# A change to a kernel

A Trainium2 kernel in Tile for eight cores. Each change is traced through the code before it is run; then its result is given, and at the end why.

## The inputs

From the reference program:

~~~python
D_MODEL = 1024
BATCH = 1
SEQ = 256
DEPTH = 2
HEAD_DIM = 64
FOX_HEADS = 8
SB_HEADS = 8
DIFF_HEADS = 4
DIFF_VDIM = 2 * HEAD_DIM
FOX_WIDTH = FOX_HEADS * HEAD_DIM
SB_WIDTH = SB_HEADS * HEAD_DIM
DIFF_QK_WIDTH = DIFF_HEADS * 2 * HEAD_DIM
DIFF_V_WIDTH = DIFF_HEADS * DIFF_VDIM
BRANCH_WIDTH = 512
N_BRANCHES = 3
Q_BLOCK = 128
FFN_DIM = 3584
N_EXPERTS = 8
TOP_K = 2
RMS_EPS = 1e-6
ALIBI_MAX_BIAS = 8.0
N_DENSE = (DEPTH + 1) // 2
N_MOE = DEPTH // 2
SPLIT_SIZES = (FOX_WIDTH, FOX_WIDTH, FOX_WIDTH, FOX_HEADS,
               SB_WIDTH, SB_WIDTH, SB_WIDTH,
               DIFF_QK_WIDTH, DIFF_QK_WIDTH, DIFF_V_WIDTH,
               N_BRANCHES * D_MODEL)
IN_DIM = sum(SPLIT_SIZES)
kernel_name = 'hybrid_fox_stickbreak_diffattn_moe_block'
_drawn_inputs = setup_float32
def setup_float32(seed: int = 0) -> dict:
    key = jax.random.key(0)
    ks = jax.random.split(key, 20)
    f32 = jnp.float32
    def nrm(k, shape, s):
        return jax.random.normal(k, shape, f32) * s
    return {
        'x': nrm(ks[0], (BATCH, SEQ, D_MODEL), 1.0),
        'c': nrm(ks[1], (BATCH, D_MODEL), 1.0),
        'w_ada': nrm(ks[2], (DEPTH, 2, D_MODEL, 3 * D_MODEL), D_MODEL ** -0.5),
        'b_ada': nrm(ks[3], (DEPTH, 2, 3 * D_MODEL), 0.01),
        'norm_g': 1.0 + nrm(ks[4], (DEPTH, 4, D_MODEL), 0.02),
        'w_in': nrm(ks[5], (DEPTH, D_MODEL, IN_DIM), D_MODEL ** -0.5),
        'fox_f_bias': 2.0 + nrm(ks[6], (DEPTH, FOX_HEADS), 0.5),
        'diff_lambda': nrm(ks[7], (DEPTH, 4, HEAD_DIM), 0.1),
        'diff_subln_g': 1.0 + nrm(ks[8], (DEPTH, DIFF_VDIM), 0.02),
        'w_branch': nrm(ks[9], (DEPTH, N_BRANCHES, BRANCH_WIDTH, D_MODEL), BRANCH_WIDTH ** -0.5),
        'w_out': nrm(ks[10], (DEPTH, D_MODEL, D_MODEL), D_MODEL ** -0.5),
        'ffn_w_gate': nrm(ks[11], (N_DENSE, D_MODEL, FFN_DIM), D_MODEL ** -0.5),
        'ffn_w_up': nrm(ks[12], (N_DENSE, D_MODEL, FFN_DIM), D_MODEL ** -0.5),
        'ffn_w_down': nrm(ks[13], (N_DENSE, FFN_DIM, D_MODEL), FFN_DIM ** -0.5),
        'moe_router': nrm(ks[14], (N_MOE, D_MODEL, N_EXPERTS), D_MODEL ** -0.5),
        'moe_w_gate': nrm(ks[15], (N_MOE, N_EXPERTS, D_MODEL, FFN_DIM), D_MODEL ** -0.5),
        'moe_w_up': nrm(ks[16], (N_MOE, N_EXPERTS, D_MODEL, FFN_DIM), D_MODEL ** -0.5),
        'moe_w_down': nrm(ks[17], (N_MOE, N_EXPERTS, FFN_DIM, D_MODEL), FFN_DIM ** -0.5),
    }
def setup_float32(seed=0):
    import zlib
    import numpy as np
    out = dict(_drawn_inputs(seed))
    spreads = {}
    factors = {}
    for name, (base, spread) in spreads.items():
        noise = np.random.default_rng([zlib.crc32(name.encode()), seed]).standard_normal(out[name].shape)
        drawn = base * np.exp(spread * noise) if base else spread * noise
        out[name] = __import__('jax').numpy.asarray(drawn.astype(out[name].dtype))
    for name, factor in factors.items():
        out[name] = (out[name] * factor).astype(out[name].dtype)
    return out
def setup_inputs():
    return {k: jnp.asarray(v).astype(jnp.bfloat16) for k, v in setup_float32(0).items()}
~~~

## The kernel

This version passes the check below. Parts that the changes do not touch are left out, as marked.

~~~python
import math
from concourse import mybir
import concourse.bass as bass
from concourse.masks import make_identity
from concourse.dve_ops import TENSOR_MUL_SAT
BF = mybir.dt.bfloat16
HF = mybir.dt.float16
F32 = mybir.dt.float32
AF = mybir.ActivationFunctionType
OP = mybir.AluOpType
AX = mybir.AxisListType
C8 = ("core_a", "core_b", "hbm")
G = [list(range(8))]
D = 1024
S = 256
NEG = -60000.0
FMAX = 3.4028234663852886e38
I32 = mybir.dt.int32
U32 = mybir.dt.uint32
ET = mybir.EngineType
def input_shard_spec():
    return {
# ... lines 23 to 33 left out
def kernel(tc, ins, outs):
# ... lines 35 to 39 left out
    HOLDS = [(115, ('y', 2)), (125, ('h', 1, 0)), (104, ('o', 1)), (83, ('h', 0, 1)), (73, ('y', 1)), (31, ('o', 0)), (41, ('y', 0)), (51, ('h', 0, 0))]
    LIMIT = 3.3
    def wload(o, i):
# ... lines 43 to 48 left out
        for q in range(len(last) - 1, -1, -1):
            if tot + last[q][1] > LIMIT:
                tc.add_manual_dep(ins_.ins, last[q][0].ins.name,
# ... lines 52 to 54 left out
        if last:
            tc.add_manual_dep(ins_.ins, last[-1][0].ins.name,
# ... lines 57 to 60 left out
    def hold(n, name):
        tc.add_manual_dep(last[n][0].ins, marks[name].ins.name,
                          mybir.DependencyInfo(mybir.DependencyClass.Sync, mybir.DependencyReason.DATA), reason="hold")
    def after(a, b):
        tc.add_manual_dep(a.ins, b.ins.name,
                          mybir.DependencyInfo(mybir.DependencyClass.NoSync, mybir.DependencyReason.DATA), reason="order")
    PE, ACT, DVE = nc.tensor, nc.scalar, nc.vector
    WA, WB, WX, WT, WR = 8, 10, (0, 3, 2), 2, 2
    act = ACT.activation
    def table(f):
        ACT.preload_act_table(f)
    def exp_table():
        ACT.preload_act_table_set("natural_log_exp_and_others")
    with tc.sbuf_pool(name="const", bufs=1) as cp, tc.sbuf_pool(name="wgt", bufs=1) as wp, \
# ... lines 75 to 78 left out
        crow = cp.tile([8, 128], BF, name="crow")
        ACT.dma_start(out=crow[:], in_=ins["c"].rearrange("o (k p) -> (o k) p", p=128))
        prow = cp.tile([128, 128], BF, name="prow")
# ... lines 82 to 85 left out
        dlam = sp.tile([4, 128], BF, name="dlam")
        rout = cp.tile([128, 8, 8], BF, name="rout")
        x_sb = ap.tile([128, 2, D], BF, name="x_sb", tag="yr")
        wload(x_sb[:, 0], ins["x"][0].rearrange("(t p) d -> p t d", p=128)[:, 0])
        def slot(nm):
            return wp.tile([128, 12032], BF, name=nm, tag="big", bufs=6)
        wada = {}
        slots = {n: slot(n) for n in ("adas", "mix0", "ffnf", "mix1", "ffnm0", "ffnm1")}
        adas = slots["adas"]
        wada00 = ap.tile([128, 3072], BF, name="wada00", tag="gm")
        def load_ada(l, h):
            i = 2 * l + h - 1
            t = (adas[:, 3072 * i:3072 * i + 3072] if i >= 0 else wada00[:]).rearrange("p (k f) -> p k f", k=8)
            src = ins["w_ada"][l, h].rearrange("(k p) f -> p k f", p=128)
            for q in range(4):
                wload(t[:, 2 * q:2 * q + 2], src[:, 2 * q:2 * q + 2])
            wada[l, h] = t
# ... lines 103 to 105 left out
        xo = ap.tile([32, D], BF, name="xo", tag="at")
        fb = cp.tile([128, 2], BF, name="fb")
        identb = cp.tile([128, 128], BF, name="identb")
        make_identity(nc, identb[:])
        ident = cp.tile([128, 128], HF, name="ident")
        make_identity(nc, ident[:])
        def const(name, dt, v, n=128):
            t = cp.tile([128, n], dt, name=name)
            DVE.memset(t[:], v)
            return t
        def sel(t, step, op, fill, base, cm):
            nc.gpsimd.affine_select(out=t[:], in_=t[:], pattern=[[step, t.shape[-1]]], compare_op=op, fill=fill, base=base, channel_multiplier=cm)
        eps = const("eps", F32, 1e-6, 1)
        ones = const("ones", HF, 1.0)
        oneD = const("oneD", BF, 1.0 / D)
# ... lines 121 to 127 left out
        big = ap.tile([128, 384], F32, name="big", tag="az")
        DVE.memset(big[:], 0.0)
        sgs = [ap.tile([128, 256], BF, name=f"sgs{i}") for i in range(2)]
        ats = [ap.tile([128, 256], BF, name=f"ats{i}") for i in range(5)]
# ... lines 132 to 136 left out
        sl = ap.tile([128, 4, 256], F32, name="sl", tag="oe")
# ... lines 138 to 143 left out
        iota = cp.tile([128, 512], HF, name="iota")
        nc.gpsimd.iota(iota[:], pattern=[[1, 512]], base=1, channel_multiplier=0, allow_small_or_imprecise_dtypes=True)
        iota8 = cp.tile([128, 8], F32, name="iota8")
        nc.gpsimd.iota(iota8[:], pattern=[[1, 8]], base=0, channel_multiplier=0, allow_small_or_imprecise_dtypes=True)
        def warm(n, bank=0, on=None):
            if n:
                on = iotaz[:] if on is None else on
                w = 1
                for d in on.shape[1:]:
                    w *= d
                t = pp.tile([128, 512], F32, name="warm", tag=f"bank{bank}")
                for _ in range(n):
                    PE.matmul(t[:, 0:w], ident[:], on, start=True, stop=True)
        W = {}
        def load_mixer(l):
            wi = ins["w_in"][l].rearrange("(k p) f -> p k f", p=128)
            hdp = pid_sp // 2
            sl_ = slots[f"mix{l}"]
            o = [0]
            def part(n, k):
                o[0] += n
                return sl_[:, o[0] - n:o[0]].rearrange("p (k f) -> p k f", k=k)
            t2 = part(3072, 8)
            t1 = part(3072, 8)
            t3 = [part(1024, 8) for _ in range(3)]
            tb = part(1024, 8)
            tb2 = part(512, 4)
            to = part(1024, 1)[:, 0, :]
            tf = part(8, 8)
            def dpart(j, b):
                for q in range(2):
                    wload(t2[:, 4 * q:4 * q + 4, 128 * j:128 * j + 128], wi[:, 4 * q:4 * q + 4, bass.ds(hdp * 128 + b, 128)])
            def hpart(j, b):
                wload(t1[:, :, 64 * j:64 * j + 64], wi[:, :, bass.ds(pid_sp * 64 + b, 64)])
            dpart(0, 3080)
            dpart(1, 3592)
            wload(tf, wi[:, :, bass.ds(pid_sp + 1536, 1)])
            if l == 0:
                for i in range(2):
                    nc.sync.dma_start(out=fb[:, i:i + 1], in_=ins["fox_f_bias"][i, bass.ds(pid_sp, 1)].unsqueeze(0).broadcast_to([128, 1]))
            for j, b in enumerate([0, 1544, 512, 2056]):
                hpart(j, b)
            dpart(2, 4104)
            hpart(4, 1024)
            hpart(5, 2568)
            for j in range(3):
                for q in range(2):
                    wload(t3[j][:, 4 * q:4 * q + 4, :], wi[:, 4 * q:4 * q + 4, bass.ds(pid_sp * 128 + 4616 + 1024 * j, 128)])
            wload(tb[0:64], ins["w_branch"][l, 0].rearrange("(r p) f -> p r f", p=64))
            wload(tb[64:128], ins["w_branch"][l, 1].rearrange("(r p) f -> p r f", p=64))
            wload(tb2, ins["w_branch"][l, 2].rearrange("(r p) f -> p r f", p=128))
            wload(to, ins["w_out"][l])
            W[l] = (t1, t2, tf, t3, tb, tb2, to)
        def gw(t, k, j, f):
            return t[:, k, 512 * j + 128 * f:512 * j + min(128 * f + 128, 448)]
        def load_ffn(gsrc, usrc, dsrc, e=None):
            nm = "f" if e is None else f"m{e}"
            sl_ = slots.pop(f"ffn{nm}", None) or slot(f"ffn{nm}")
            t = sl_[:, 0:7680].rearrange("p (k f) -> p k f", k=8)
            g = gsrc.rearrange("(k p) f -> p k f", p=128)
            u = usrc.rearrange("(k p) f -> p k f", p=128)
            for q in range(4):
                wload(t[:, 2 * q:2 * q + 2, 0:448], g[:, 2 * q:2 * q + 2, :])
                wload(t[:, 2 * q:2 * q + 2, 512:960], u[:, 2 * q:2 * q + 2, :])
            d = sl_[:, 7680:7680 + 4096].rearrange("p (k f) -> p k f", k=4)
            ds_ = dsrc[0:384].rearrange("(k p) f -> p k f", p=128)
            for q in range(3):
                wload(d[:, q:q + 1, :], ds_[:, q:q + 1, :])
            d = [d[:, q, :] for q in range(4)]
            if e is not None and e % 2:
                d[3] = shared[0]
            shared[0] = d[3]
            p0 = 0 if e is not None and e % 2 == 0 else 64
            wload(d[3][p0:p0 + 64, :], dsrc[384:448, :])
            return t, d
# ... lines 219 to 225 left out
        pc_ = pp.tile([128, 1024], BF, name="ppar", tag="bank5")
        PE.transpose(pc_[:, 0:8], crow[:], identb[0:8, 0:8])
        c_sb = cp.tile([128, 8], F32, name="c_sb")
# ... lines 229 to 231 left out
        cs = cp.tile([128, 8], F32, name="cs")
# ... lines 233 to 236 left out
        csil = cp.tile([128, 8, 2], BF, name="csil")
        DVE.tensor_copy(csil[:, :, 0], cs[:])
        DVE.tensor_tensor(csil[:, :, 1], cs[:], csil[:, :, 0], op=OP.subtract)
        ppar2 = pp.tile([128, 1024], BF, name="ppar2", tag="bank6")
        PE.transpose(ppar2[:, 0:128], prow[:], identb[:])
        par = cp.tile([128, 128], F32, name="par")
# ... lines 243 to 246 left out
        identf = cp.tile([8, 8], F32, name="identf")
        DVE.tensor_copy(identf[:], ident[0:8, 0:8])
        iotaz = cp.tile([128, 512], BF, name="iotaz")
        DVE.memset(iotaz[:], 0.0)
        def ada_mm(ps, i, l, h):
            w = wada[l, h]
            for t in range(3):
                for k in range(8):
                    PE.matmul(ps[:, 6 * i + 2 * t:6 * i + 2 * t + 2], w[:, k, 128 * t:128 * t + 128], csil[:, k, :], start=(k == 0), stop=(k == 7))
        def exchange(*parts):
            dsts = [p[0] for p in parts]
            with tc.collective(replica_groups=G, shared_outs=dsts, sems=len(parts)) as cc:
                sems = list(cc.sems)
                inc = [cc.remote_dma_broadcast_einops(d, s_, remote_sem=r, **{kind: pat}) for (d, s_, kind, pat), r in zip(parts, sems)]
                for d, r, n in zip(dsts, sems, inc):
                    cc.wait_inc(r, n, acquire=[d])
        def gather(dst, src, pattern):
            exchange((dst, src, "repeat", pattern))
        mods = {}
        ss = cp.tile([128, 2], F32, name="ss")
        rs0 = cp.tile([128, 2], F32, name="rs0")
        junk = ap.tile([128, D], F32, name="junk", tag="hev", bufs=2)
        xh = ap.tile([128, 2, D], HF, name="xh", tag="yb")
        def x_hat(t):
            act(junk[:], x_sb[:, t, :], AF.Square, accum_out=ss[:, t:t + 1])
            act(rs0[:, t:t + 1], ss[:, t:t + 1], AF.Ln, scale=1.0 / D, bias=eps[:])
            act(rs0[:, t:t + 1], rs0[:, t:t + 1], AF.Exp, scale=-0.5)
            DVE.tensor_scalar_mul(xh[:, t, :], x_sb[:, t, :], rs0[:, t:t + 1])
        x_hat(0)
        psa = pp.tile([128, 512], F32, name="ada00", tag="bank7")
        ada_mm(psa, 0, 0, 0)
        ar = cp.tile([128, 3], F32, name="adar00")
        DVE.tensor_reduce(ar[:], psa[:, 0:6].rearrange("p (t a) -> p t a", a=2), axis=AX.X, op=OP.add)
        m0 = cp.tile([128, 3], F32, name="m0")
        DVE.tensor_tensor(m0[:], ar[:], bada[:, 0, :], op=OP.add)
        M0 = cp.tile([128, 24], F32, name="M0")
        gather(M0[:].rearrange("p (r t) -> p r t", t=3), m0[:], "R p t -> S p R t")
        mods[0, 0] = M0[:]
        nlam = cp.tile([128, 2], F32, name="nlam")
        pr = sp.tile([4, 64], F32, name="pr")
        DVE.tensor_tensor(pr[:], dlam[:, 0:64], dlam[:, 64:128], op=OP.mult)
        s2 = sp.tile([4, 1], F32, name="s2")
        DVE.tensor_reduce(s2[:], pr[:], axis=AX.X, op=OP.add)
        s2b = sp.tile([4, 128], F32, name="s2b")
# ... lines 291 to 293 left out
        XB = [0, 0, 0, 0, 1, 1, 1, 2]
        pxt = [pp.tile([128, 4, 256], HF, name=f"xt{b}", tag=f"bank{[0, 1, 3][b]}") for b in range(3)]
# ... lines 296 to 299 left out
        pla = pp.tile([128, 512], F32, name="pla", tag="bank6")
# ... lines 301 to 304 left out
        def prep(l, h):
            m = mods[l, h]
            A = cp.tile([128, 8], F32, name=f"A{l}{h}")
            DVE.tensor_scalar_add(A[:], m[:, 8:16], 1.0)
            DVE.tensor_tensor(A[:], A[:], gall[:, l, 2 * h, :], op=OP.mult)
            GG = cp.tile([128, 8], F32, name=f"GG{l}{h}")
            DVE.tensor_tensor(GG[:], m[:, 16:24], gall[:, l, 2 * h + 1, :], op=OP.mult)
            return A, m[:, 0:8], GG
        mp = {(0, 0): prep(0, 0)}
        hT = ap.tile([128, 8, S], HF, name="hT0", tag="hev", bufs=2)
        A, B, _ = mp[0, 0]
        for k in range(8):
            src = pxt[XB[k]][:, k % 4, :]
            if XB[k] != 1:
                DVE.tensor_scalar(hT[:, k, :], src, A[:, k:k + 1], B[:, k:k + 1], op0=OP.mult, op1=OP.add)
            else:
                act(hT[:, k, :], src, AF.Identity, scale=A[:, k:k + 1], bias=B[:, k:k + 1])
        lam4 = sp.tile([128, 4], F32, name="lam4")
        DVE.tensor_copy(lam4[:], pla[:, 0:4])
        for l in range(2):
            DVE.scalar_tensor_tensor(nlam[:, l:l + 1], lam4[:, 2 * l + 1:2 * l + 2], -(0.8 - 0.6 * math.exp(-0.3 * l)), lam4[:, 2 * l:2 * l + 1], op0=OP.add, op1=OP.subtract)
        mb = cp.tile([128, 256], HF, name="mb")
        DVE.tensor_tensor(mb[:], big[:, bass.ds(128 - half * 128, 256)], sl[:].rearrange("p a b -> p (a b)")[:, bass.ds(hd * 256, 256)], op=OP.add)
        nfb = cp.tile([128, 2], F32, name="nfb")
        xT = cp.tile([128, 8, 32], F32, name="xT")
        sxx = cp.tile([128, 32], F32, name="sxx")
        msm = cp.tile([128, 3, 3], F32, name="msm")
        M3 = cp.tile([128, 3, 24], F32, name="M3")
        rout32 = cp.tile([128, 8, 8], F32, name="rout32")
        rB = cp.tile([8, 1], F32, name="rB")
        def small_setup():
            pt = pp.tile([128, 1024], BF, name="xot", tag="bank6")
            for k in range(8):
                PE.transpose(pt[:, 32 * k:32 * k + 32], xo[:, 128 * k:128 * k + 128], identb[0:32, 0:32])
            DVE.tensor_copy(xT[:].rearrange("p k t -> p (k t)"), pt[:, 0:256])
            own_squares()
            DVE.tensor_copy(rout32[:], rout[:])
        sqx = []
        def own_squares():
            sq = sp.tile([128, 8, 32], BF, name="sqx", tag="vd")
            sqx.append(sq[:])
            act(sq[:], xT[:], AF.Square)
            st = pp.tile([128, 512], F32, name="stx", tag="bank7")
            for k in range(8):
                PE.matmul(st[:, 0:32], oneD[:], sq[:, k, :], start=(k == 0), stop=(k == 7))
            DVE.tensor_copy(sxx[:], st[:, 0:32])
        LM = [(0, 1), (1, 0), (1, 1)]
        def later_mods(*which):
            n = len(which)
            a = LM.index(which[0])
            ps = pp.tile([128, 512], F32, name="adas", tag=f"bank{7 if n == 1 else 6}")
            for i, (l, h) in enumerate(which):
                ada_mm(ps, i, l, h)
            r = cp.tile([128, 3 * n], F32, name=f"adarr{n}")
            def finish():
                DVE.tensor_reduce(r[:], ps[:, 0:6 * n].rearrange("p (t a) -> p t a", a=2), axis=AX.X, op=OP.add)
                DVE.tensor_tensor(msm[:, a:a + n, :].rearrange("p a t -> p (a t)"), r[:], bada[:, 1 + a:1 + a + n, :].rearrange("p a t -> p (a t)"), op=OP.add)
            MM = cp.tile([128, 8, 3 * n], F32, name=f"MM{n}")
            def prepare():
                DVE.tensor_copy(M3[:, a:a + n, :].rearrange("p a (r t) -> p a r t", t=3), MM[:].rearrange("p r (a t) -> p a r t", t=3))
                for i, w in enumerate(which):
                    mods[w] = M3[:, a + i, :]
                    mp[w] = prep(*w)
            return finish, prepare, (MM[:], msm[:, a:a + n, :].rearrange("p a t -> p (a t)"), "repeat", "R p t -> S p R t")
        def router_shift():
            prb = pp.tile([128, 512], F32, name="prb", tag="bank6")
            for k in range(8):
                PE.matmul(prb[0:8, 0:1], rout32[:, k, :], M3[:, 2, k:k + 1], start=(k == 0), stop=(k == 7))
            DVE.tensor_copy(rB[:], prb[0:8, 0:1])
        def bk(v):
            return v.unsqueeze(2).broadcast_to([128, 8, 32])
        def bt(v):
            return v.unsqueeze(1).broadcast_to([128, 8, 32])
        def rsqrt_ms(o, i):
            act(o, i, AF.Ln, bias=eps[:])
            act(o, o, AF.Exp, scale=-0.5)
        H2 = [slice(0, 4), slice(4, 8)]
        def bh(v):
            return v.unsqueeze(1).broadcast_to([128, 4, 32])
        def bkh(v, c):
            return v[:, c].unsqueeze(2).broadcast_to([128, 4, 32])
        def chain(yps, l, h, nxt, pre=None, mods2=None, warms=(0, 0)):
            sqy = sp.tile([128, 8, 32], BF, name="sqy", tag="kT")
            yg = sp.tile([128, 8, 32], F32, name="yg")
            xy = sp.tile([128, 8, 32], BF, name="xy", tag="dk")
            st = pp.tile([128, 512], F32, name="st", tag="bank7")
            for i, c in enumerate(H2):
                act(sqy[:, c], yps[i], AF.Square)
                if nxt is not None:
                    DVE.tensor_tensor(xy[:, c], yps[i], pre[1][:, c], op=OP.mult)
                if nxt is None or i == 0:
                    DVE.tensor_tensor(yg[:, c], yps[i], bkh(mp[l, h][2], c), op=OP.mult)
            for k in range(8):
                PE.matmul(st[:, 0:32], oneD[:], sqy[:, k, :], start=(k == 0), stop=(k == 7))
            r = sp.tile([128, 32], F32, name="rstd")
            if nxt is None:
                rsqrt_ms(r[:], st[:, 0:32])
                DVE.tensor_tensor(yg[:], yg[:], bt(r[:]), op=OP.mult)
                xb = sp.tile([128, 8, 32], BF, name="xb", tag="dk")
                DVE.tensor_tensor(xb[:], xT[:], yg[:], op=OP.add)
                return xb
            rsqrt_ms(r[:], st[:, 0:32])
            st2 = pp.tile([128, 512], F32, name="st2", tag="bank1")
            for k in range(8):
                PE.matmul(st2[:, 32:64], pre[0][:, k, :], sqy[:, k, :], start=(k == 0), stop=(k == 7))
            for k in range(8):
                PE.matmul(st2[:, 64:96], twoD[:], xy[:, k, :], start=(k == 0), stop=(k == 7))
            if mods2 is not None:
                extra = mods2()
            warm(WB if nxt != (1, 1) else 4)
            q = sp.tile([128, 32], F32, name="qs")
            q2 = sp.tile([128, 32], F32, name="qs2")
            DVE.tensor_scalar_add(q[:], st[:, 0:32], eps[:])
            DVE.reciprocal(q[:], q[:])
            DVE.tensor_tensor(yg[:, H2[1]], yps[1], bkh(mp[l, h][2], H2[1]), op=OP.mult)
            DVE.tensor_tensor(q[:], st2[:, 32:64], q[:], op=OP.mult)
            xa = sp.tile([128, 8, 32], F32, name="xa")
            ya_ = sp.tile([128, 8, 32], F32, name="yga")
            A, B, _ = mp[nxt]
            DVE.tensor_tensor(q[:], q[:], sxx[:], op=OP.add)
            DVE.tensor_tensor(q2[:], st2[:, 64:96], r[:], op=OP.mult)
            DVE.tensor_tensor(q[:], q[:], q2[:], op=OP.add)
            r2 = sp.tile([128, 32], F32, name="rstd2")
            DVE.tensor_tensor(xa[:], xT[:], bk(A[:]), op=OP.mult)
            DVE.tensor_tensor(ya_[:], yg[:], bk(A[:]), op=OP.mult)
            rsqrt_ms(r2[:], q[:])
            DVE.tensor_tensor(ya_[:], ya_[:], bt(r[:]), op=OP.mult)
            DVE.tensor_tensor(xa[:], xa[:], ya_[:], op=OP.add)
            lga = None
            if nxt == (1, 1):
                pl = pp.tile([128, 512], F32, name="pl", tag="bank6")
                for k in range(8):
                    PE.matmul(pl[0:8, 0:32], rout32[:, k, :], xa[:, k, :], start=(k == 0), stop=(k == 7))
            hx = sp.tile([128, 8, 32], F32, name="hx", tag="yga")
            DVE.tensor_tensor(hx[:], xa[:], bt(r2[:]), op=OP.mult)
            hm = sp.tile([128, 8, 32], HF, name="hm", tag="vs")
            marks["h", l, h] = DVE.tensor_tensor(hm[:], hx[:], bk(B), op=OP.add)
            if nxt == (1, 1):
                lgo = sp.tile([8, 32], F32, name="lgo")
                DVE.tensor_tensor(lgo[:], pl[0:8, 0:32], r2[0:8, :], op=OP.mult)
                DVE.tensor_scalar_add(lgo[:], lgo[:], rB[:])
            ev = ap.tile([128, 8, S], HF, name="hev", tag="hev", bufs=2)
            parts = [(ev[:].rearrange("p k (r t) -> p k r t", t=32), hm[:], "repeat", "R p k t -> S p k R t")]
            if nxt == (1, 1):
                lga = sp.tile([8, 8, 32], F32, name="lga")
                parts.insert(0, (lga[:], lgo[:], "repeat", "R p t -> S p R t"))
            if mods2 is not None:
                parts.append(extra[2])
                extra[0]()
            exchange(*parts)
            DVE.tensor_tensor(yg[:], yg[:], bt(r[:]), op=OP.mult)
            DVE.tensor_tensor(xT[:], xT[:], yg[:], op=OP.add)
            if nxt == (1, 1):
                return ev, lga
            warm(warms[0], on=hm[:])
            own_squares()
            warm(warms[1], on=sqx[-1])
            return ev, (extra[1] if mods2 is not None else None)
        def reduce_y(yacc, between=None, warms=0, wbank=0, mark=None, of=None):
            yb = ap.tile([128, 2, 8, 128], HF, name="yb")
            for i in range(4):
                eng = DVE.tensor_copy if i % 2 == 0 else ACT.copy
                m_ = eng(yb[:, i // 2].rearrange("p s (k t) -> p k s t", t=32)[:, 2 * (i % 2):2 * (i % 2) + 2], yacc[i][:].rearrange("p (k s t) -> p k s t", k=2, t=32))
            marks["y", mark] = m_
            if mark is None:
                exp_table()
            yr = ap.tile([128, 2, 8, 128], HF, name="yr")
            parts = [(yr[:, c], yb[:, c], "rearrange", "R p S f -> S p R f") for c in range(2)]
            res = None
            if between is not None:
                fin, res, part = between()
                fin()
                parts.append(part)
            exchange(*parts)
            if between is not None:
                small_setup()
            pre = None
            if of is not None:
                GG = mp[of][2]
                g2 = sp.tile([128, 8], F32, name="g2")
                DVE.scalar_tensor_tensor(g2[:], GG[:], 1.0 / D, GG[:], op0=OP.mult, op1=OP.mult)
                xg = sp.tile([128, 8, 32], F32, name="xg", tag="nsf")
                DVE.tensor_tensor(xg[:], xT[:], bk(GG[:]), op=OP.mult)
                gt = ap.tile([128, 8, 128], BF, name="gt", tag="hev", bufs=2)
                DVE.tensor_copy(gt[:], g2[:].unsqueeze(2).broadcast_to([128, 8, 128]))
                pre = (gt, xg)
            warm(warms, bank=wbank)
            py = [pp.tile([128, 512], F32, name="pyr", tag=f"bank{6 - c}") for c in range(2)]
            for c in range(2):
                for r in range(8):
                    PE.matmul(py[c][:, 0:128], ident[:], yr[:, c, r, :], start=(r == 0), stop=(r == 7))
            if between is not None:
                res()
            return [p[:, 0:128].rearrange("p (k t) -> p k t", t=32) for p in py], pre
        def accs():
            return [pp.tile([128, 512], F32, name=f"yacc{i}", tag=f"bank{2 + i}") for i in range(4)]
        def mixer(l, hT):
            t1, t2, tf, t3, tb, tb2, to = W[l]
            lam_init = 0.8 - 0.6 * math.exp(-0.3 * l)
            def bank(b, name, dt=F32):
                return pp.tile([128, 512 if dt == F32 else 1024], dt, name=name, tag=f"bank{b}")
            def acc(o, lhs, rhs):
                for k in range(8):
                    PE.matmul(o, lhs(k), rhs(k), start=(k == 0), stop=(k == 7))
            def mm(o, a, b, start=False, stop=False):
                PE.matmul(o, a, b, start=start, stop=stop, skip_group_check=True)
            def hk(k):
                return hT[:, k, :]
            pf = bank(7, "pf")
            pd = bank(2, "pd")
            acc(pd[:, 0:256], lambda k: t2[:, k, 0:128], hk)
            acc(pd[:, 256:512], lambda k: t2[:, k, 128:256], hk)
            dq = sp.tile([128, 128], HF, name="dq")
            DVE.tensor_scalar_mul(dq[:], pd[:, bass.ds(half * 128, 128)], 0.125)
            dk = sp.tile([128, 256], HF, name="dk")
            ACT.copy(dk[:], pd[:, 256:512])
            for t in range(2):
                acc(pf[:, t:t + 1], lambda k: hT[:, k, 128 * t:128 * t + 128], lambda k: tf[:, k, :])
            DVE.tensor_scalar_mul(nfb[:, l:l + 1], fb[:, l:l + 1], -1.0)
            f1 = sp.tile([128, 2], F32, name="f1")
            DVE.tensor_scalar(f1[:], pf[:, 0:2], -1.0, nfb[:, l:l + 1], op0=OP.mult, op1=OP.add)
            f2 = sp.tile([128, 2], F32, name="f2")
            act(f2[:], f1[:], AF.Abs)
            act(f2[:], f2[:], AF.Exp, scale=-1.0)
            act(f2[:], f2[:], AF.Ln, bias=1.0)
            pq = bank(0, "pq")
            acc(pq[:, 0:256], lambda k: t1[:, k, 0:128], hk)
            qT = sp.tile([128, 256], HF, name="qT")
            DVE.tensor_scalar_mul(qT[:], pq[:, 0:256], 0.125)
            sf = sp.tile([128, 2], F32, name="sf")
            DVE.scalar_tensor_tensor(sf[:], f1[:], 0.0, f2[:], op0=OP.max, op1=OP.add)
            sfh = sp.tile([128, 2, 2], HF, name="sfh")
            DVE.tensor_copy(sfh[:, 0, :], sf[:])
            DVE.tensor_tensor(sfh[:, 1, :], sf[:], sfh[:, 0, :], op=OP.subtract)
            nsf = sp.tile([128, 4, 128], HF, name="nsf")
# ... lines 540 to 545 left out
            mx = sp.tile([128, 4], F32, name="mx")
            sm = sp.tile([128, 4], F32, name="sm")
            rc = sp.tile([128, 4], F32, name="rc")
            pde = sp.tile([128, 2, 256], HF, name="pde")
# ... lines 550 to 552 left out
            kT = sp.tile([128, 256], HF, name="kT")
# ... lines 554 to 560 left out
            dgd = sp.tile([128, 2, 128], HF, name="dgd")
# ... lines 562 to 578 left out
            az = sp.tile([128, 384], F32, name="az")
# ... lines 580 to 591 left out
            vd = sp.tile([128, 2, 128], HF, name="vd")
            DVE.tensor_copy(vd[:].rearrange("p a b -> p (a b)"), pv[:, 0:256])
            eTd = sp.tile([128, 256], HF, name="eTd")
            DVE.tensor_copy(eTd[:], pTd[:, 0:256])
            acc(pvs[:, 128:256], lambda k: hT[:, k, 128:256], lambda k: t1[:, k, 256:384])
            spz = sp.tile([128, 384], F32, name="spz")
            DVE.scalar_tensor_tensor(spz[:], pz[:, 0:384], 0.0, az[:], op0=OP.max, op1=OP.add)
            pe = sp.tile([128, 384], HF, name="pe")
# ... lines 600 to 605 left out
            gm = ap.tile([128, 1536], F32, name="gm", tag="gm")
            gs = gm[:, 0:768]
            mg = gm[:, 768:1536].rearrange("p (a b) -> p a b", a=3)
            def gdst(n):
                return pgB[:, 0:256] if n == 1 else pgA[:, 256 * (n // 2):256 * (n // 2) + 256]
            def gate(n, k0, k1):
                for k in range(k0, k1):
                    PE.matmul(gdst(n), t3[n][:, k, :], hT[:, k, :], start=(k == 0), stop=(k == 7))
# ... lines 614 to 617 left out
            vs = sp.tile([128, 2, 128], HF, name="vs")
            ACT.copy(vs[:].rearrange("p a b -> p (a b)"), pvs[:, 0:256])
            DVE.reciprocal(rc[:, 0:2], sm[:, 0:2])
            dgf = sp.tile([128, 2, 128], HF, name="dgf")
            for j in range(2):
                DVE.tensor_scalar_mul(dgf[:, j, :], ident[:], rc[:, j:j + 1])
            dsq = sp.tile([128, 128], F32, name="dsq")
            dss = sp.tile([128, 1], F32, name="dss")
# ... lines 626 to 633 left out
            ae = sp.tile([128, 384], HF, name="ae")
            act(ae[:], pz[:, 0:384], AF.Exp)
            table(AF.Sigmoid)
            eT = sp.tile([128, 384], HF, name="eT")
            DVE.tensor_copy(eT[:], pTf[:, 0:384])
            odn = sp.tile([128, 128], HF, name="odn")
# ... lines 640 to 647 left out
            od = sp.tile([128, 128], HF, name="od")
            DVE.tensor_scalar(od[:], pot[:, 0:128], subgf[:, l:l + 1], 1.0 - lam_init, op0=OP.mult, op1=OP.mult)
            oex = ap.tile([128, 3072], HF, name="oex", tag="oe")
            oed = oex[:, 0:1024].rearrange("p (r f) -> p r f", r=8)
            oe = oex[:, 1024:3072].rearrange("p (r f) -> p r f", r=8)
            osl = sp.tile([128, 256], HF, name="osl")
# ... lines 654 to 658 left out
            for n in (0, 2, 1):
                act(gs[:, 256 * n:256 * n + 256], gdst(n), AF.Sigmoid)
            exp_table()
            pb2 = bank(1, "pb2")
# ... lines 663 to 670 left out
            mb_ = sp.tile([128, 256], HF, name="mgb", tag="eTd")
            ya = accs()
            for c in (slice(0, 128), slice(128, 256)):
                c1 = slice(256 + c.start, 256 + c.stop)
                DVE.tensor_tensor(mg[:, 0, c], pb0[:, c], gs[:, c], op=OP.mult)
                DVE.tensor_tensor(mg[:, 1, c], pb1[:, c], gs[:, c1], op=OP.mult)
                DVE.tensor_tensor(mg[:, 0, c], mg[:, 0, c], mg[:, 2, c], op=OP.add)
                DVE.tensor_tensor(mb_[:, c], mg[:, 0, c], mg[:, 1, c], op=OP.add)
                for j in range(8):
                    PE.matmul(ya[j // 2][:, 256 * (j % 2) + c.start:256 * (j % 2) + c.stop], to[:, 128 * j:128 * j + 128], mb_[:, c], start=True, stop=True)
            return ya
        ffnw = load_ffn(ins["ffn_w_gate"][0], ins["ffn_w_up"][0], ins["ffn_w_down"][0])
        ya = mixer(0, hT)
        load_mixer(1)
        moew = [load_ffn(ins["moe_w_gate"][0, e], ins["moe_w_up"][0, e], ins["moe_w_down"][0, e], e) for e in range(8)]
        py, pre = reduce_y(ya, lambda: later_mods((0, 1)), warms=3, mark=0, of=(0, 0))
        hh, more = chain(py, 0, 0, (0, 1), pre, lambda: later_mods((1, 0), (1, 1)), warms=(5, 3))
        table(AF.Silu)
        ya = accs()
        at = ap.tile([128, 4, S], HF, name="at", tag="at")
        wt, wd = ffnw
        def fdown(f):
            p0 = 64 if f == 3 else 0
            for j in range(8):
                PE.matmul(ya[j // 2][:, 256 * (j % 2):256 * (j % 2) + 256], wd[f][p0:128, 128 * j:128 * j + 128], at[p0:128, f, :],
                          start=(f == 0 and j % 2 == 0), stop=(f == 3), skip_group_check=True)
        for f in range(4):
            pg = pp.tile([128, 512], F32, name="pgu", tag=f"bank{f % 2}")
            p0 = 64 if f == 3 else 0
            for j in range(2):
                o = pg[64 * j:64 * j + 64, 0:256] if f == 3 else pg[:, 256 * j:256 * j + 256]
                for k in range(8):
                    PE.matmul(o, gw(wt, k, j, f), hh[:, k, :], start=(k == 0), stop=(k == 7))
            if f == 0:
                more()
                router_shift()
            up = pg[64:128, 0:256] if f == 3 else pg[:, 256:512]
            sg = sp.tile([128, 256], F32, name="sg", tag=["az", "spz"][f % 2])
            act(sg[p0:128, :], pg[0:128 - p0, 0:256], AF.Silu)
            DVE.tensor_tensor(at[p0:128, f, :], sg[p0:128, :], up, op=OP.mult)
            if f > 0:
# ... lines 712 to 714 left out
        py, pre = reduce_y(ya, warms=WA, mark=1, of=(0, 1))
        hT, _ = chain(py, 0, 1, (1, 0), pre, warms=(5, 3))
        ya = mixer(1, hT)
        py, pre = reduce_y(ya, warms=WA, mark=2, of=(1, 0))
        hh, lga = chain(py, 1, 0, (1, 1), pre)
        gu = [pp.tile([128, 512], F32, name=f"gu{i}", tag=f"bank{i}") for i in range(2)]
        ya = accs()
        for i in range(2):
            DVE.memset(gu[i][:], 0.0)
        table(AF.Silu)
        for q in range(3):
            ACT.copy(ya[q][:], iotaz[:])
        warm(6, bank=6)
        prt = gu[0]
# ... lines 729 to 731 left out
        hTok = ap.tile([128, 2, D], HF, name="hTok", tag="yr")
        warm(1, bank=6)
        ptk = [pp.tile([128, 1024], HF, name="ptk", tag=f"bank{6 + t}") for t in range(2)]
        def to_rows(t):
            for k in range(8):
                PE.transpose(ptk[t][:, 128 * k:128 * k + 128], hh[:, k, 128 * t:128 * t + 128], ident[:])
# ... lines 738 to 741 left out
        m8 = sp.tile([128, 2, 8], F32, name="m8")
        mi = sp.tile([128, 2, 8], U32, name="mi")
# ... lines 744 to 747 left out
        z2 = sp.tile([128, 2], F32, name="z2")
        DVE.tensor_tensor(z2[:], m8[:, :, 1], m8[:, :, 0], op=OP.subtract)
        mf = sp.tile([128, 2, 2], F32, name="mf")
        DVE.tensor_copy(mf[:], mi[:, :, 0:2])
        iob = iota8[:].unsqueeze(1).broadcast_to([128, 2, 8])
        isk = [sp.tile([128, 2, 8], HF, name=f"is{a}") for a in range(2)]
        for a in range(2):
            DVE.tensor_tensor(isk[a][:], iob, mf[:, :, a:a + 1].broadcast_to([128, 2, 8]), op=OP.is_equal)
        mk = sp.tile([128, 2, 8], HF, name="mk")
        DVE.tensor_tensor(mk[:], isk[0][:], isk[1][:], op=OP.add)
        lt = [sp.tile([128, 2, 8], HF, name=f"lt{a}") for a in range(2)]
# ... lines 759 to 767 left out
        ci = sp.tile([1, 8], I32, name="ci")
        DVE.tensor_scalar_max(ci[:], pos[0:1, 16:24], 1.0)
        slot1 = sp.tile([128, 2, 8], F32, name="slot1")
        poss = sp.tile([128, 32], F32, name="poss")
# ... lines 772 to 774 left out
        warm(WR, bank=6)
# ... lines 776 to 779 left out
        P = {}
        def onehot(e):
            P[e] = ap.tile([128, 2, 256], BF, name="P", tag="P", bufs=2) if e % 4 < 2 else sp.tile([128, 2, 256], BF, name="P", tag=["pde", "nsf"][e % 2])
            for t in range(2):
                p = (nc.gpsimd if e else DVE).tensor_scalar(P[e][:, t, :], iota[:, 0:256], slot1[:, t, e:e + 1], None, op0=OP.is_equal)
            if e:
                lastp.append(p)
        lastp = []
        onehot(0)
        _, cnt[ET.DVE] = nc.values_load_multi_w_load_instructions(ci[0:1, :], engines=[ET.DVE], min_val=1, max_val=256, skip_runtime_bounds_check_because=why)
        def shapes(e):
            c = cnt[ET.PE][e]
            PE.move_shape([PE.shape_register(e)], [[(1, c)]])
            c = cnt[ET.Activation][e]
            ACT.move_shape([ACT.shape_register(e), ACT.shape_register(8 + e)], [[(1, c)], [(1, c), (256, 2)]])
            c = cnt[ET.DVE][e]
            DVE.move_shape([DVE.shape_register(e), DVE.shape_register(8 + e)], [[(1, c), (256, 2)], [(1, c)]])
        def dmm(e, o, w, r, **k):
            g = PE.shape_register(e)
            PE.matmul(o.shape_from_register(g), w, r.shape_from_register(g), skip_group_check=True, **k)
        hTg = {}
        def gather_e(e, h_):
            if h_ == 0:
                shapes(e)
                hTg[e] = ap.tile([128, 8, 256], BF, name="hTg", tag="hev", bufs=2)
            for q in range(2):
                gp = ya[q] if e == 0 and h_ == 1 else pp.tile([128, 512], F32, name="gp", tag=f"bank{6 + q}")
# ... lines 807 to 823 left out
        def beside(e):
            after(nc.gpsimd.tensor_copy(moew[e][0][:, :, 448:512], moew[e][0][:, :, 896:960]), lastp[-1])
# ... lines 826 to 830 left out
        ps = []
        oi = sp.tile([1, 8], I32, name="oi")
        DVE.tensor_copy(poss[:], pos[:, 0:32])
        DVE.tensor_scalar_min(oi[:], poss[0:1, 24:32], 512.0)
        def offsets():
            _, o_ = nc.values_load_multi_w_load_instructions(oi[0:1, :], engines=[ET.Activation, ET.DVE], min_val=0, max_val=512, skip_runtime_bounds_check_because="clamped to 512 above")
            off.extend(o_)
        def packing():
            w12 = sp.tile([128, 2, 2], F32, name="w12")
            DVE.tensor_scalar(w12[:, 0, :], z2[:], -0.5, 0.5, op0=OP.mult, op1=OP.add)
            DVE.tensor_scalar(w12[:, 1, :], z2[:], 0.5, 0.5, op0=OP.mult, op1=OP.add)
            pse = sp.tile([128, 2, 8], F32, name="pse")
            DVE.scalar_tensor_tensor(pse[:], poss[:, 0:16].rearrange("p (a b) -> p a b", a=2), 1.0, poss[:, 24:32].unsqueeze(1).broadcast_to([128, 2, 8]), op0=OP.add, op1=OP.add)
            ps12 = sp.tile([128, 2, 2], F32, name="ps12")
            for a in range(2):
                pm = sp.tile([128, 2, 8], F32, name="pm", bufs=2)
                DVE.tensor_tensor(pm[:], pse[:], isk[a][:], op=OP.mult)
                DVE.tensor_reduce(ps12[:, a, :], pm[:], axis=AX.X, op=OP.add)
            ps.extend([ps12, w12])
        Cmb = ap.tile([128, 4, 256], HF, name="Cmb", tag="at")
        pcx = []
        def combine_cols(t):
            if t == 0:
                pcx.append(ap.tile([128, 2, 2, 512], HF, name="pc", tag="yb"))
            pc = pcx[0][:, t]
            for a in range(2):
                nc.gpsimd.tensor_scalar(pc[:, a, :], iota[:], ps[0][:, a, t:t + 1], ps[1][:, a, t:t + 1], op0=OP.is_equal, op1=OP.mult)
            nc.gpsimd.tensor_tensor(pc[:, 0, :], pc[:, 0, :], pc[:, 1, :], op=OP.add)
        def combine_rows():
            pcs = pp.tile([128, 1024], HF, name="pcs", tag="bank6")
            for t in range(2):
                for s_ in range(4):
                    PE.transpose(pcs[:, 256 * s_ + 128 * t:256 * s_ + 128 * t + 128], pcx[0][:, t, 0, 128 * s_:128 * s_ + 128], ident[:])
            ACT.copy(Cmb[:].rearrange("p a b -> p (a b)"), pcs[:])
        yT = [ap.tile([128, 4, 768], HF, name=f"yT{i}", tag=["oe", "gm"][i]) for i in range(2)]
# ... lines 866 to 880 left out
        def down(e, f):
            for j in (0, 1, 4, 5, 6, 7, 2, 3):
                dmm(e, ya[j // 2][:, 256 * (j % 2):256 * (j % 2) + 256], moew[e][1][f][:, 128 * j:128 * j + 128], ats[f + (f == 3 and e % 2)][:],
                    start=(f == 0 and j % 2 == 0), stop=(f == 3))
        def evac(e, half_):
            for q in (half_, 2 + half_):
                o = yT[q // 2][:, 2 * (q % 2):2 * (q % 2) + 2, bass.ds(off[e], 256)]
                (DVE.tensor_copy if q < 2 else ACT.copy)(o, ya[q][:].rearrange("p (a b) -> p a b", a=2))
        def slots_to_rows(s_):
            pt = pp.tile([128, 1024], HF, name="yst", tag=f"bank{[6, 7, 2, 3][s_]}")
            for j in range(8):
                PE.transpose(pt[:, 128 * j:128 * j + 128], yT[j // 4][:, j % 4, 128 * s_:128 * s_ + 128], ident[:])
            for q in range(2):
                (DVE.tensor_copy if q == 0 else ACT.copy)(yS[s_ // 2][:, s_ % 2, 512 * q:512 * q + 512], pt[:, 512 * q:512 * q + 512])
        def to_tokens(s_):
            for j in range(8):
                PE.matmul(yt[j // 2][:, 256 * (j % 2):256 * (j % 2) + 256], yS[s_ // 2][:, s_ % 2, 128 * j:128 * j + 128], Cmb[:, s_, :],
                          start=(s_ == 0 and j % 2 == 0), stop=(s_ == 3), skip_group_check=True)
        yS = []
        for i in range(32):
# ... lines 901 to 924 left out
            if i == 31:
                warm(WT, bank=7)
                yS.append(ap.tile([128, 2, D], HF, name="yS0", tag="yb"))
# ... lines 928 to 937 left out
        yt = [pp.tile([128, 512], F32, name=f"ytok{i}", tag=f"bank{b}") for i, b in enumerate([0, 1, 6, 7])]
        to_tokens(0)
        to_tokens(1)
        yS.append(ap.tile([128, 2, D], HF, name="yS1", tag="hev", bufs=2))
# ... lines 942 to 945 left out
        py, _ = reduce_y(yt, warms=9, wbank=4)
        xb = chain(py, 1, 1, None)
        po = pp.tile([128, 1024], BF, name="pout", tag="bank0")
# ... lines 949 to 951 left out
        ob = sp.tile([128, 256], BF, name="ob", tag="vd")
        DVE.tensor_copy(ob[:], po[:, 0:256])
        oall = ap.tile([128, 8, 256], BF, name="oall", tag="hev", bufs=2)
# ... lines 955 to 961 left out
~~~

## The check

Each version is built for the chip and then run in the instruction-level simulator with its race detector on. The run must end, and the outputs must be finite and agree with the reference within bounds. A version can fail by a data race, a semaphore race, a deadlock, NaN or inf, wrong values, a read of memory that it has not written, or a refusal by the build. The simulator fills memory that was never written with NaN and refuses most reads of bytes that still belong to an earlier tile. Tile gives a tile its slot at its first write; tiles of one tag take their slots in the order in which the code first writes them, while other ready work may be reordered; a deadlock over slots is found when the kernel is built. The race detector takes semaphore waits and drains, with what follows from them, as order. Queue order serves between TensorE's matmuls and transposes, except in the row-tile case below; on another engine it does not order a compute instruction's write after an earlier compute instruction's read, whatever the distance. It also counts as data races, when nothing orders them, two engines on one PSUM bank and 32-partition quadrant, reads included; two matmuls from different row tiles of one tiling mode into one bank and quadrant; and two Pool instructions in which different Q7 cores both read or both write the same 16 partitions, the cores being counted from each operand's start partition. A wait on an engine's compute instruction covers its earlier compute instructions. Most reads of SBUF or PSUM bytes last written under another tensor's name are refused, padding included.

## Change 1, to the kernel above

~~~diff
--- before.py
+++ after.py
@@ -352,7 +352,7 @@
         def later_mods(*which):
             n = len(which)
             a = LM.index(which[0])
-            ps = pp.tile([128, 512], F32, name="adas", tag=f"bank{7 if n == 1 else 6}")
+            ps = pp.tile([128, 512], F32, name="adas", tag=f"bank{7 if n == 1 else 4}")
             for i, (l, h) in enumerate(which):
                 ada_mm(ps, i, l, h)
             r = cp.tile([128, 3 * n], F32, name=f"adarr{n}")
@@ -385,28 +385,34 @@
             return v[:, c].unsqueeze(2).broadcast_to([128, 4, 32])
         def chain(yps, l, h, nxt, pre=None, mods2=None, warms=(0, 0)):
             sqy = sp.tile([128, 8, 32], BF, name="sqy", tag="kT")
+            st = pp.tile([128, 512], F32, name="st", tag="bank7")
+            GG = mp[l, h][2]
             yg = sp.tile([128, 8, 32], F32, name="yg")
-            xy = sp.tile([128, 8, 32], BF, name="xy", tag="dk")
-            st = pp.tile([128, 512], F32, name="st", tag="bank7")
-            for i, c in enumerate(H2):
-                act(sqy[:, c], yps[i], AF.Square)
-                if nxt is not None:
-                    DVE.tensor_tensor(xy[:, c], yps[i], pre[1][:, c], op=OP.mult)
-                if nxt is None or i == 0:
-                    DVE.tensor_tensor(yg[:, c], yps[i], bkh(mp[l, h][2], c), op=OP.mult)
-            for k in range(8):
-                PE.matmul(st[:, 0:32], oneD[:], sqy[:, k, :], start=(k == 0), stop=(k == 7))
             r = sp.tile([128, 32], F32, name="rstd")
             if nxt is None:
+                for i, c in enumerate(H2):
+                    act(sqy[:, c], yps[i], AF.Square)
+                    DVE.tensor_tensor(yg[:, c], yps[i], bkh(GG, c), op=OP.mult)
+                for k in range(8):
+                    PE.matmul(st[:, 0:32], oneD[:], sqy[:, k, :], start=(k == 0), stop=(k == 7))
                 rsqrt_ms(r[:], st[:, 0:32])
                 DVE.tensor_tensor(yg[:], yg[:], bt(r[:]), op=OP.mult)
                 xb = sp.tile([128, 8, 32], BF, name="xb", tag="dk")
                 DVE.tensor_tensor(xb[:], xT[:], yg[:], op=OP.add)
                 return xb
-            rsqrt_ms(r[:], st[:, 0:32])
+            gt, xg, xa, GGA = pre
+            B = mp[nxt][1]
+            xy = sp.tile([128, 8, 32], BF, name="xy", tag="dk")
+            ya_ = sp.tile([128, 8, 32], F32, name="yga")
+            for i, c in enumerate(H2):
+                act(sqy[:, c], yps[i], AF.Square)
+                DVE.tensor_tensor(xy[:, c], yps[i], xg[:, c], op=OP.mult)
+                DVE.tensor_tensor(ya_[:, c], yps[i], bkh(GGA, c), op=OP.mult)
+            for k in range(8):
+                PE.matmul(st[:, 0:32], oneD[:], sqy[:, k, :], start=(k == 0), stop=(k == 7))
             st2 = pp.tile([128, 512], F32, name="st2", tag="bank1")
             for k in range(8):
-                PE.matmul(st2[:, 32:64], pre[0][:, k, :], sqy[:, k, :], start=(k == 0), stop=(k == 7))
+                PE.matmul(st2[:, 32:64], gt[:, k, :], sqy[:, k, :], start=(k == 0), stop=(k == 7))
             for k in range(8):
                 PE.matmul(st2[:, 64:96], twoD[:], xy[:, k, :], start=(k == 0), stop=(k == 7))
             if mods2 is not None:
@@ -414,25 +420,20 @@
             warm(WB if nxt != (1, 1) else 4)
             q = sp.tile([128, 32], F32, name="qs")
             q2 = sp.tile([128, 32], F32, name="qs2")
-            DVE.tensor_scalar_add(q[:], st[:, 0:32], eps[:])
-            DVE.reciprocal(q[:], q[:])
-            DVE.tensor_tensor(yg[:, H2[1]], yps[1], bkh(mp[l, h][2], H2[1]), op=OP.mult)
+            act(q[:], st[:, 0:32], AF.Ln, bias=eps[:])
+            act(r[:], q[:], AF.Exp, scale=-0.5)
+            act(q[:], q[:], AF.Exp, scale=-1.0)
+            DVE.tensor_tensor(q2[:], st2[:, 64:96], r[:], op=OP.mult)
             DVE.tensor_tensor(q[:], st2[:, 32:64], q[:], op=OP.mult)
-            xa = sp.tile([128, 8, 32], F32, name="xa")
-            ya_ = sp.tile([128, 8, 32], F32, name="yga")
-            A, B, _ = mp[nxt]
-            DVE.tensor_tensor(q[:], q[:], sxx[:], op=OP.add)
-            DVE.tensor_tensor(q2[:], st2[:, 64:96], r[:], op=OP.mult)
+            DVE.tensor_tensor(q2[:], q2[:], sxx[:], op=OP.add)
             DVE.tensor_tensor(q[:], q[:], q2[:], op=OP.add)
             r2 = sp.tile([128, 32], F32, name="rstd2")
-            DVE.tensor_tensor(xa[:], xT[:], bk(A[:]), op=OP.mult)
-            DVE.tensor_tensor(ya_[:], yg[:], bk(A[:]), op=OP.mult)
             rsqrt_ms(r2[:], q[:])
             DVE.tensor_tensor(ya_[:], ya_[:], bt(r[:]), op=OP.mult)
             DVE.tensor_tensor(xa[:], xa[:], ya_[:], op=OP.add)
             lga = None
             if nxt == (1, 1):
-                pl = pp.tile([128, 512], F32, name="pl", tag="bank6")
+                pl = pp.tile([128, 512], F32, name="pl", tag="bank4")
                 for k in range(8):
                     PE.matmul(pl[0:8, 0:32], rout32[:, k, :], xa[:, k, :], start=(k == 0), stop=(k == 7))
             hx = sp.tile([128, 8, 32], F32, name="hx", tag="yga")
@@ -452,6 +453,8 @@
                 parts.append(extra[2])
                 extra[0]()
             exchange(*parts)
+            for i, c in enumerate(H2):
+                DVE.tensor_tensor(yg[:, c], yps[i], bkh(GG, c), op=OP.mult)
             DVE.tensor_tensor(yg[:], yg[:], bt(r[:]), op=OP.mult)
             DVE.tensor_tensor(xT[:], xT[:], yg[:], op=OP.add)
             if nxt == (1, 1):
@@ -478,16 +481,24 @@
             exchange(*parts)
             if between is not None:
                 small_setup()
+            def early():
+                GG, A = mp[of[0]][2], mp[of[1]][0]
+                GGA = sp.tile([128, 8], F32, name="GGA")
+                DVE.tensor_tensor(GGA[:], GG[:], A[:], op=OP.mult)
+                xa = sp.tile([128, 8, 32], F32, name="xa")
+                DVE.tensor_tensor(xa[:], xT[:], bk(A[:]), op=OP.mult)
+                return gt, xg, xa, GGA
             pre = None
             if of is not None:
-                GG = mp[of][2]
+                GG = mp[of[0]][2]
                 g2 = sp.tile([128, 8], F32, name="g2")
                 DVE.scalar_tensor_tensor(g2[:], GG[:], 1.0 / D, GG[:], op0=OP.mult, op1=OP.mult)
                 xg = sp.tile([128, 8, 32], F32, name="xg", tag="nsf")
                 DVE.tensor_tensor(xg[:], xT[:], bk(GG[:]), op=OP.mult)
                 gt = ap.tile([128, 8, 128], BF, name="gt", tag="hev", bufs=2)
                 DVE.tensor_copy(gt[:], g2[:].unsqueeze(2).broadcast_to([128, 8, 128]))
-                pre = (gt, xg)
+                if between is None:
+                    pre = early()
             warm(warms, bank=wbank)
             py = [pp.tile([128, 512], F32, name="pyr", tag=f"bank{6 - c}") for c in range(2)]
             for c in range(2):
@@ -495,6 +506,7 @@
                     PE.matmul(py[c][:, 0:128], ident[:], yr[:, c, r, :], start=(r == 0), stop=(r == 7))
             if between is not None:
                 res()
+                pre = early()
             return [p[:, 0:128].rearrange("p (k t) -> p k t", t=32) for p in py], pre
         def accs():
             return [pp.tile([128, 512], F32, name=f"yacc{i}", tag=f"bank{2 + i}") for i in range(4)]
@@ -683,7 +695,7 @@
         ya = mixer(0, hT)
         load_mixer(1)
         moew = [load_ffn(ins["moe_w_gate"][0, e], ins["moe_w_up"][0, e], ins["moe_w_down"][0, e], e) for e in range(8)]
-        py, pre = reduce_y(ya, lambda: later_mods((0, 1)), warms=3, mark=0, of=(0, 0))
+        py, pre = reduce_y(ya, lambda: later_mods((0, 1)), warms=3, mark=0, of=((0, 0), (0, 1)))
         hh, more = chain(py, 0, 0, (0, 1), pre, lambda: later_mods((1, 0), (1, 1)), warms=(5, 3))
         table(AF.Silu)
         ya = accs()
@@ -712,10 +724,10 @@
                 fdown(f - 1)
         fdown(3)
         exp_table()
-        py, pre = reduce_y(ya, warms=WA, mark=1, of=(0, 1))
+        py, pre = reduce_y(ya, warms=WA, mark=1, of=((0, 1), (1, 0)))
         hT, _ = chain(py, 0, 1, (1, 0), pre, warms=(5, 3))
         ya = mixer(1, hT)
-        py, pre = reduce_y(ya, warms=WA, mark=2, of=(1, 0))
+        py, pre = reduce_y(ya, warms=WA, mark=2, of=((1, 0), (1, 1)))
         hh, lga = chain(py, 1, 0, (1, 1), pre)
         gu = [pp.tile([128, 512], F32, name=f"gu{i}", tag=f"bank{i}") for i in range(2)]
         ya = accs()
~~~

### Trace

1. The hunks in order.
- `later_mods`: the two-part `adas` moves from tag `bank6` to `bank4`; the one-part one stays in `bank7`.
- `chain` head: `yg` is written later; `GG` is bound; `gt, xg, xa, GGA = pre`; `ya_` (slot `yga`) is now written straight from `yps` with `GGA`; the last-call branch keeps its own loop.
- `chain` middle: `add` and `reciprocal` on DVE become `Ln`, `Exp`, `Exp` on ACT over `st` (bank 7), `q`, `r`; the additions are regrouped; `xa` is no longer written here; `pl` moves from `bank6` to `bank4`.
- `chain` tail: both halves of `yg` are formed after `exchange`, from `yps` (banks 6 and 5).
- `reduce_y`: `early()` writes the new `GGA` and the moved `xa`; `pre` becomes a 4-tuple.
- Three call sites: `of` becomes a pair.

2. Names and the order of Python execution. Does `early()` find its entries?
Mark 0: `of=((0, 0), (0, 1))`, with `between` present, so `early()` runs after `res()`. `res` is `prepare`, which sets `mp[w] = prep(*w)` for (0,1); `mp[0,0]` exists from before.
Mark 1: `((0, 1), (1, 0))`; (1,0) comes from `more()` at `f == 0` of the dense FFN, which is traced before `reduce_y`.
Mark 2: `((1, 0), (1, 1))`; (1,1) comes from that same `more()`.
Last call: no `of`, no `between`, so `early` is never called, `pre` is None, and `chain(py, 1, 1, None)` returns before the unpacking. In `early`, `gt` and `xg` are closure variables, assigned in the `of` block before either call. `B = mp[nxt][1]` is also defined: for (0,1) since `res()`.

3. Data of `early()`. `GGA` [128,8] F32 = `GG[:]` times `A[:]`, both SBUF tiles from `prep` starting at partition 0; written whole before `bkh(GGA, c)` reads columns 0:4 and 4:8. Growth is 32 bytes a buffer.
`xa` reads `xT`. At mark 0 `xT` is written by `DVE.tensor_copy(xT[:]...)` in `small_setup()`, which precedes `early()`. At marks 1 and 2 it was last written by `DVE.tensor_tensor(xT[:], xT[:], yg[:], op=OP.add)` of the preceding chain, so the value is the one that the old chain would have read.
The `xa` slot: previous readers are `pl` and `hx` of the preceding chain, and the new write comes at the next `reduce_y`. Between this write and its own reads in `chain`, no printed tile of tag `xa` is first written. That step raises no fault.

4. The algebra. Old: `yg = y*GG`, `ya_ = yg*A`, times r, plus `xT*A`. New: `ya_ = y*(GG*A)`, times r, plus `xa = xT*A`. Equal up to rounding.
Old `q = 1/(st+eps)`; new `q = exp(-ln(st+eps))`, and `r = exp(-0.5*ln(st+eps))`, with r taken before q is overwritten. Then `q2 = st2[64:96]*r + sxx` and `q = st2[32:64]*q + q2`, the same three terms. After the exchange `yg = yps*GG` in both halves, times r, added to `xT`; the first half lost its early write and got it back in `for i, c in enumerate(H2)`.
Exp is a few hundred ULP at most, by the Trainium skill's page "ScalarE: Activation LUTs", so q is off by about 2e-5 relative in one term of a mean square; r already carried such an error. A top-2 flip would need a near tie of that size. Small, not nil.
`Square`, `Ln`, `Exp` appear together in the old chain already, and `exp_table()` asks for the set having both exp and ln.

5. Bank 4 for `adas`. Who held it? `yacc2` of `ya` (`tag=f"bank{2 + i}"`, i = 2). Its only readers after the mixer are the `yb` copies in `reduce_y`, i = 2 on DVE. `adas` is first written in `chain` through `mods2()`, after those reads. It is read by `finish()`, called as `extra[0]()` before `exchange`. The next bank 4 tile is the FFN's `yacc2`, first written in `fdown(0)`. That is a chain without a cycle: yacc2 copies, adas matmuls, reduce, FFN matmuls.
Groups within `adas`: 6 column pairs of 8 matmuls, each group finished before the next `start`, so clearing the bits of the bank leaves finished data intact. The same columns 0:12 are read by `ps[:, 0:6 * n]`, n = 2.

6. Bank 4 for `pl`. At `nxt == (1, 1)` the previous holder is mixer 1's `yacc2`, copied out at mark 2. `pl[0:8, 0:32]` is written in eight matmuls, read by `lgo` on DVE, whole. The next holder is the MoE's `yacc2`, written in full by `ACT.copy(ya[q][:], iotaz[:])` for q = 0, 1, 2. Reads of older bytes are excluded there.

7. Banks 6 and 5, now held past `exchange`. Could a tile needing bank 6 or 5 stand before the late `yg` read and be needed by it?
Chain 0: after `py[0]` in bank 6 the next is `prb` in `router_shift()`, later than the chain; formerly `adas` sat between, and its move removes that. `py[1]` in bank 5 is followed by FFN `yacc3`, also later.
Chain 1: next in banks 6 and 5 come mixer tiles (partly unprinted), all after the chain returns, as `ya = mixer(1, hT)`.
Chain 2: next in bank 6 is `warm(6, bank=6)`; in bank 5, `yacc3`. `pl` in bank 6 would have been the deadlock; it moved.
The late `yg` needs only `yps`, `GG`, and `r`, none of which waits for those tiles. `warm(WB...)`, `warm(warms[0])` use bank 0; `own_squares` uses bank 7 after `st`. No cycle over slots.

8. Bank 7 and `st`. Its readers are now one ACT `Ln`; then `stx` from `own_squares` follows. Formerly ACT and DVE both read `st`; removing the DVE read removes a dependency and leaves nothing uncovered, since `q` on DVE comes from ACT's write, a tracked read.

9. ACT neighbours: `act(q, st)`, `act(r, q)`, `act(q, q)`. The third writes `q` after the second read it, on one engine, where queue order does not serve. Is it ordered? Tile tracks write-after-read over tile accesses on `q` and emits the semaphore waits; no critical section encloses this. Closed by that tracking, not by the queue. The DVE reads `q2 <- r` and `q <- q` come afterwards with cross-engine dependencies.

10. PSUM conflicts. ACT `Square` on `yps[i]` and DVE `xy`, `ya_` on the same bank: same tile, and Tile serialises a same-bank pair of two engines within a tensor. The late DVE `yg` reads meet no writer in banks 5 or 6 until release. One PSUM input per DVE instruction: `yps` with `xg`, `GGA` or `GG`; `st2` with `r` or `q`. Legal.

11. Slots `yga`, `dk`, `nsf`, `hev`. `ya_` in `yga` is last read by the `xa` addition; then `hx` takes the slot. `xy` in `dk` comes after the mixer's `dk`; `xg` in `nsf` is read only by `xy`. `gt`, then `ev` in `hev`, are in the old order. `marks["h", l, h]` is still set before its use by the holds, and its predecessors gained only `early()`, which needs no new load: (0,1) and later modulations were already required for `A`. The collective's parts and semaphore counts are unchanged.

12. Weighing. No fault has been followed to a failure. The riskiest new access is the late `DVE.tensor_tensor(yg[:, c], yps[i], bkh(GG, c), op=OP.mult)`, which keeps banks 6 and 5 alive; it is closed by the `bank4` tags of `adas` and `pl`. Residual risk lies in rounding at the router and in the unprinted mixer tags. The forecast is a pass.

Verdict before the run: it passes the check (chance of passing: 90 in 100).

### Result

The version passed the check.

## Why change 1 passed

A near version deadlocked:

~~~text
concourse.bass_interp.DeadlockException: Deadlock detected!
Tile adas_948 (needed by I-949, InstMatmult from kernel.py::255) is waiting for a slot of tag 'bank6' of pool 'ps' (bufs=1); all of that tag's slots are held by pyr_883.
If the tiles on a line above must be live at the same time, raise bufs= for their tag or give some of them another tag.
Core 0, ins I-702, InstDMACopy from kernel.py::47 deadlocked waiting for instruction I-1207, InstTensorCopy from kernel.py::470 to complete in instruction I-702
Core 0, ins I-703, InstDMACopy from kernel.py::47 deadlocked waiting for instruction I-702, InstDMACopy from kernel.py::47 to start in instruction I-703
[cut]
~~~

From that version to this one:

~~~diff
--- before.py
+++ after.py
@@ -353,5 +353,5 @@
             n = len(which)
             a = LM.index(which[0])
-            ps = pp.tile([128, 512], F32, name="adas", tag=f"bank{7 if n == 1 else 6}")
+            ps = pp.tile([128, 512], F32, name="adas", tag=f"bank{7 if n == 1 else 4}")
             for i, (l, h) in enumerate(which):
                 ada_mm(ps, i, l, h)
@@ -434,5 +434,5 @@
             lga = None
             if nxt == (1, 1):
-                pl = pp.tile([128, 512], F32, name="pl", tag="bank6")
+                pl = pp.tile([128, 512], F32, name="pl", tag="bank4")
                 for k in range(8):
                     PE.matmul(pl[0:8, 0:32], rout32[:, k, :], xa[:, k, :], start=(k == 0), stop=(k == 7))
~~~

The easiest place to break is the lifetime of `pyr` in banks 6 and 5. The change reads `yps` again after `exchange(*parts)`, in `DVE.tensor_tensor(yg[:, c], yps[i], bkh(GG, c), op=OP.mult)`, and a slot is released only after all accessors of its tile. A tile that is first written between `pyr` and those late reads therefore needs another bank wherever they cannot run ahead of it.

The near version kept `adas` under `bank6`. Its message says that `adas_948`, needed by matmul I-949, waits for a slot of `bank6` that is held by `pyr_883`. `adas` feeds `extra[0]()` and a part of the same exchange, and the last reads of `pyr` are traced after that exchange. By data alone those reads do not need `adas`. What held them back is not named in the printed part of the message; the exchange's `cc.wait_inc` by itself holds no engine, and the late reads touch none of its `acquire=` buffers. The waiting copies I-702 and I-703 look like a consequence.

Tag `bank4` for two parts keeps this right: mixer 0's `yacc2` has been copied out by then, and the next holder is written in the FFN. `pl` stood in the same place for `nxt == (1, 1)`. It also moved to `bank4`; a version with `pl` alone left in `bank6` is not shown.

On a chip. No chip run of this version is shown, and a pass in the simulator leaves that open.

The trace in hindsight. The forecast was right. Step 7 decided it: it took the banks held past `exchange` and closed them on the moved `adas` and `pl`. Its data argument, that the late `yg` needs only `yps`, `GG` and `r`, would hold in the near version too, so the tags are what close it.

Step 1: "`xa` is no longer written here" is false; `DVE.tensor_tensor(xa[:], xa[:], ya_[:], op=OP.add)` stays in `chain`, and only the `xT` product moved.

Step 3: "previous readers are `pl` and `hx`" is false; `pl` exists only for (1, 1), and no `early()` follows that chain.

Step 11: "gained only `early()`" is false; `act(q[:], q[:], AF.Exp, scale=-1.0)` on ACT now also precedes `hm`.

The result settles the rounding at the router and the unprinted mixer tags for this check.

To carry over. When a change moves a read of a PSUM tile past an exchange, list every tile that is first written between that tile's own first write and the moved read, and check that each has another bank tag wherever the read cannot run ahead of it.
